# A change to a kernel

A Trainium2 kernel in raw Bass. Each change is traced through the code before it is run; then its result is given, and at the end why.

## The inputs

From the reference program:

~~~python
D_MODEL = 1024
BATCH = 1
SEQ = 256
DEPTH = 2
DEC_BATCH = 8
DEC_SEQ = 8
PAST_LEN = 1024
PAGE_SIZE = 128
N_A_LAYERS = DEPTH // 2
N_B_LAYERS = DEPTH - N_A_LAYERS
POOL_WINDOWS = (2, 4, 8, 16)
N_POOL_GROUPS = len(POOL_WINDOWS)
POOL_GROUP_DIM = D_MODEL // N_POOL_GROUPS
POOL_STATE = max(POOL_WINDOWS) - 1
N_HEADS = 16
HEAD_DIM = D_MODEL // N_HEADS
N_KV_HEADS = 4
HEADS_PER_KV = N_HEADS // N_KV_HEADS
CMP_BLOCK = 32
CMP_STRIDE = 16
CMP_HIDDEN = 2 * HEAD_DIM
SEL_BLOCK = 64
N_SEL = 16
WINDOW = 512
Q_BLOCK = 128
SEL_Q_BLOCK = 64
N_PAGED_SLOTS = 4
ROPE_THETA = 10000.0
SCALE = HEAD_DIM ** -0.5
N_GROUPS = 4
EXPERTS_PER_GROUP = 4
N_EXPERTS = N_GROUPS * EXPERTS_PER_GROUP
D_EXPERT = 512
TOP_K_INNER = 2
EPS = 1e-6
NEG = -1e30
TINY = 1e-30
BIG = 1e4
kernel_name = 'yoco_pool_nsa_hmoe_step'
~~~

The reference program's inputs, by name, type and shape:

~~~text
x_prompt: float32 [1, 256, 1024]
x_sample: float32 [8, 8, 1024]
state_pool: float32 [1, 8, 15, 1024]
cache_kv: float32 [80, 128, 4, 4, 64]
page_table: int32 [8, 8]
state_win: float32 [8, 512, 2, 4, 64]
norm_mix: float32 [2, 1024]
norm_ffn: float32 [2, 1024]
pool_w: float32 [1, 4, 256, 256]
pool_scale: float32 [1, 1024]
kv_norm: float32 [1024]
w_kv: float32 [1024, 1536]
k_norm: float32 [3, 64]
cmp_pe: float32 [2, 32, 64]
cmp_w1: float32 [2, 2048, 128]
cmp_b1: float32 [2, 128]
cmp_w2: float32 [2, 128, 64]
w_qg: float32 [1, 1024, 1072]
q_norm: float32 [1, 64]
w_o: float32 [1, 1024, 1024]
router_group: float32 [2, 1024, 4]
router_expert: float32 [2, 1024, 16]
w_gate_up: float32 [2, 16, 1024, 1024]
w_down: float32 [2, 16, 512, 1024]
~~~

## The kernel

This version passes the check below. Parts that the changes do not touch are left out, as marked.

~~~python
import math
from contextlib import ExitStack, contextmanager
import concourse.bass as bass
from concourse import mybir
F32 = mybir.dt.float32
F32R = mybir.dt.float32r
I32 = mybir.dt.int32
ALU = mybir.AluOpType
ACT = mybir.ActivationFunctionType
AX = mybir.AxisListType
P = 128
D = 1024
KD = D // P
# ... lines 14 to 33 left out
NE, NG, EPG, FE = 16, 4, 4, 512
# ... lines 35 to 76 left out
    PE = 45152
# ... lines 78 to 110 left out
        M = {}
# ... lines 112 to 121 left out
        M["ps"] = [ctx.enter_context(nc.psum_tensor(f"bank{i}", [P, 512], F32)) for i in range(8)]
# ... lines 123 to 161 left out
def const(M, name, rows=P):
    table, at, w = CONST[name]
    return M[table][0:rows, at:at + w]
def keep_streaming(nc, M, bank, n):
    for _ in range(n):
        nc.tensor.matmul(M["ps"][bank][:, 0:2 * P], const(M, "ident"), M["C"][:, 0:2 * P], start=True, stop=True)
# ... lines 168 to 239 left out
def pool_mixer(nc, I, O, M):
    A, H, XT, ps, ahead = M["A"], M["H"], M["XT"], M["ps"], M["ahead"]
# ... lines 242 to 246 left out
    S = STATE * NSEQ
    with ExitStack() as ctx:
# ... lines 249 to 256 left out
        projected, added, stored = sem("pool_projected"), sem("pool_added"), sem("pool_stored")
# ... lines 258 to 311 left out
        def _(dve):
# ... lines 313 to 328 left out
            for i, rows in enumerate(TILE_ROWS):
                for half in range(2):
# ... lines 331 to 334 left out
                    V.tensor_tensor(H[0:rows, i, cols], H[0:rows, i, cols], prod[0:rows, cols], ALU.add).then_inc(added, 1)
            dve.wait_ge(added, 2 * NT)
        @block.tensor
        def _(pe):
# ... lines 339 to 354 left out
            for i, rows in enumerate(TILE_ROWS):
                for half in range(2):
                    n = 2 * i + half
                    if n >= 4:
                        pe.wait_ge(added, n - 3)
# ... lines 360 to 375 left out
PAIRS = NE // 2
# ... lines 377 to 395 left out
def last_unit_at(layer, place):
    last = UNITS * PAIRS - 1
# ... lines 398 to 420 left out
def ffn_front(nc, I, M, R, layer):
    H, XT, ps, stat, XP = M["H"], M["XT"], M["ps"], M["stat"], R["xp"]
# ... lines 423 to 427 left out
    with ExitStack() as ctx:
# ... lines 429 to 491 left out
        def _(pe):
# ... lines 493 to 526 left out
            if layer:
                keep_streaming(nc, M, 7, 9)
# ... lines 529 to 537 left out
            if layer:
                keep_streaming(nc, M, 7, 8)
# ... lines 540 to 607 left out
def low_part(nc, dve, M, R, high, i, done):
    H, XP, stat, rows = M["H"], R["xp"], M["stat"], TILE_ROWS[i]
    if high is not None:
# ... lines 611 to 654 left out
    st.add(V.tensor_scalar(over[:, :, :], rank[:, :, :], float(CAP), None, ALU.is_ge))
    st.add(V.tensor_tensor(over[:, :, :], over[:, :, :], comb[:, :, :], ALU.mult))
    flag, count, hit = R["list"][0:1, 0:NE], R["list"][0:1, NE:2 * NE], R["route"][0:1, 0:MAXOVER * NE]
    st.add(V.tensor_scalar(flag, R["total"][0:1, :], float(CAP), None, ALU.is_gt))
    st.add(V.tensor_copy(count, flag))
    step = 1
    while step < NE:
        tmp = R["route"][0:1, MAXOVER * NE:MAXOVER * NE + NE]
        st.add(V.tensor_copy(tmp, count))
        st.add(V.tensor_tensor(count[:, step:], tmp[:, step:], tmp[:, 0:NE - step], ALU.add))
        step *= 2
    hitv = hit.rearrange("p (k e) -> p k e", k=MAXOVER)
    ranked = const(M, "experts", 1)[:, 0:MAXOVER].unsqueeze(2).broadcast_to([1, MAXOVER, NE])
    st.add(V.tensor_tensor(hitv, count.unsqueeze(1).broadcast_to([1, MAXOVER, NE]), ranked, ALU.subtract))
    st.add(V.tensor_scalar(hit, hit, 1.0, None, ALU.is_equal))
    st.add(V.tensor_tensor(hitv, hitv, flag.unsqueeze(1).broadcast_to([1, MAXOVER, NE]), ALU.mult))
    st.add(V.tensor_tensor(hitv, hitv, const(M, "experts", 1).unsqueeze(1).broadcast_to([1, MAXOVER, NE]), ALU.mult))
    ids = R["list"][0:1, 2 * NE:2 * NE + MAXOVER]
    st.add(V.tensor_reduce(ids, hitv, AX.X, ALU.add))
    st.add(V.tensor_copy(R["over"][0:1, 0:MAXOVER], ids))
    V.tensor_copy(R["over"][0:1, MAXOVER:MAXOVER + 1], count[:, NE - 1:NE]).then_inc(listed, 1)
def reach(eng, sem, value):
    if value > 0:
        eng.wait_ge(sem, value)
def moe(nc, I, O, M, R, layer):
    H, ps, XP, RW = M["H"], M["ps"], R["xp"], M["ring"]
    ident, slots = const(M, "ident"), const(M, "slots")
    unit_in, used, early_hidden = M["unit_in"], M["unit_used"], M["ahead"]
    FH = FE // 2
    NM = 2 * NT
    with ExitStack() as ctx:
        def sb(name, shape, dtype=F32):
            return ctx.enter_context(nc.sbuf_tensor(f"moe{layer}_{name}", shape, dtype))
        SG = sb("gather", [P, NT, BATCH * CAP], F32R)
        XS = piece(M, RING * 2 * D, P, KD, BATCH * CAP)
        SIL, HR = sb("silu", [P, 2, FH]), sb("hidden", [P, 2, FH])
        HT = sb("hiddenT", [P, 2, 2, P])
        ST = sb("scatter", [P, TOK], F32R)
        YP = sb("down_parts", [P, 2, 2, FE], F32R)
        WS = sb("slot_weight", [P, 2])
        sem = lambda n: new_sem(nc, M, f"moe{layer}_{n}")
        sg, gathered, xs = sem("gather_ready"), sem("rows_gathered"), sem("gatheredT_ready")
        silu, hid, hturned, ht = sem("silu_ready"), sem("hidden_ready"), sem("hidden_turned"), sem("hiddenT_ready")
        sturned, st_ready, ws = sem("scatter_turned"), sem("scatter_ready"), sem("slot_weight_ready")
        exp_in, exp_out, weighed, wchain = sem("exp_asked"), sem("exp_done"), sem("weights_ready"), sem("weights_chain")
        lowest, gT, gi = sem("later_low_ready"), M["gT"], (1, 4)[layer]
        down_half = sem("down_first_half")
        yh, yl, scattered, added = sem("down_high"), sem("down_low"), sem("scattered"), sem("added")
        ident_in = sem("ident_rounded")
        words = M["ring"][:, :, :, :].rearrange("p r a n -> p (r a n)")
        def part(at, *dims):
            n = dims[0] * dims[1]
            at += KD * TOK + Map.WQG
            return words[:, at:at + n].rearrange("p (k n) -> p k n", k=dims[0])
        GU, DN = part(0, KD, 2 * FE), part(KD * 2 * FE, NF, D)
        end = KD * 2 * FE + NF * D
        XO, SO, HO = part(end, KD, TOK), part(end + KD * TOK, NF, TOK), part(end + (KD + NF) * TOK, NF, TOK)
        x_in, w_in, turn = sem("over_x_landed"), sem("over_weights_landed"), sem("over_turn")
        o_pair, o_silu, o_hid, y_ready, y_added = (sem("over_gate_up_ready"), sem("over_silu_ready"), sem("over_hidden_ready"),
                                                   sem("over_y_ready"), sem("over_y_added"))
        DG = part(end + (KD + 2 * NF) * TOK, NT, P)
        diag, wide, normed = sem("over_scales_on_diagonal"), sem("over_scales_spread"), sem("over_x_normed")
        listed, over_done, y_stored, comb, stat = (sem("over_listed"), sem("over_done"), sem("y_stored"), R["comb_over"],
                                                   M["stat"])
        block = ctx.enter_context(nc.Block())
        def over_count(eng):
            eng.wait_ge(listed, 1)
            return eng.value_load(R["over"][0:1, MAXOVER:MAXOVER + 1], min_val=0, max_val=MAXOVER)
        def over_list(eng, n, body, before=None, behind=None):
            with eng.If(n > 0):
                if before:
                    before()
                with eng.Fori(0, MAXOVER) as k:
                    with eng.If(n > k):
                        e = eng.value_load(R["over"][0:1, bass.ds(k, 1)], min_val=0, max_val=NE - 1)
                        body(k, e)
                if behind:
                    behind()
        def landings(n):
            return 16 * (n // RING + 1)
# ... lines 735 to 741 stand in the diff
            return UNITS * (e // 2) + 4 * (e % 2) + 4
        @block.sync
        def _(sp):
            if layer == 0:
                sp.wait_ge(early_hidden.hidden, 6)
                for n in range(early_hidden.FREE + 2, RING):
                    load_unit(sp, I, M, layer, n)
                early_hidden.store(sp, M, 2, early_hidden.last.rearrange("p k n -> p (k n)"))
                for stored in early_hidden.stored[1:]:
                    sp.wait_ge(stored, 16)
                load_unit(sp, I, M, layer, early_hidden.FREE)
            for n in range(RING if layer == 0 else 0, UNITS * PAIRS):
                if layer and n in PRELOADED + EARLY:
                    continue
                reach(sp, used, n - RING + 1)
                load_unit(sp, I, M, layer, n)
            if layer == 0:
                words = RW[:, :, :, :].rearrange("p r a n -> p (r a n)")
                for c in range(3):
                    at = KD * TOK + Map.WKV + c * 4096
                    sp.wait_ge(used, last_unit_at(0, (at + 4095) // (2 * D)) + 1)
                    sp.dma_start(words[:, at:at + 4096], I["kv_columns"][c]).then_inc(M["kv_in"][c], 16)
            def load_x():
                sp.wait_ge(used, UNITS * PAIRS)
                sp.dma_start(XO[:, :, :].rearrange("p k t -> p (k t)"), M["spill"]).then_inc(x_in, 16)
            def load(k, e):
                sp.wait_ge(turn, k + 1)
                for w, src in ((GU, I["gate_up_units"]), (DN, I["down_units"])):
                    sp.dma_start(w[:, :, :].rearrange("p (u k) n -> p u (k n)", k=2),
                                 src[layer][bass.ds(e, 1)].rearrange("a u p n -> p (a u) n")).then_inc(w_in, 16)
            def over_ended():
                sp.wait_ge(over_done, 1)
            over_list(sp, over_count(sp), load, load_x, over_ended)
            if layer:
                for i, rows in enumerate(TILE_ROWS):
                    dst = O["y_prompt"][0, i * P:(i + 1) * P, :] if i < 2 else O["y_sample"].rearrange("b t d -> (b t) d")
                    sp.wait_ge(added, NM * (PAIRS - 1) + NT + i + 1)
                    sp.dma_start(dst, H[0:rows, i, :]).then_inc(y_stored, 16)
                sp.wait_ge(y_stored, 16 * NT)
        @block.tensor
        def _(pe):
            def gather(b, c):
                n = KD * b + c
                if c == 0:
                    if b:
                        pe.wait_ge(st_ready, BP * b)
                        pe.wait_ge(ws, 2 * BP * b)
                        pe.wait_ge(added, NM * (BP * b - 1))
                reach(pe, xs, n - 2)
                for part, i in ((0, 0), (1, 0), (0, 1), (1, 1), (0, 2)):
                    if c == 0 and part == 0:
                        pe.wait_ge(sg, NT * b + i + 1)
                    if n == 0 and i + part == 2:
                        pe.wait_ge(lowest, i)
# ... lines 796 to 806 stand in the diff
                    if k % 2 == 0:
                        pe.wait_ge(unit_in[n % RING], landings(n))
                    if x == 0:
                        pe.wait_ge(xs, KD * b + k + 1)
                    w = RW[:, place_of(layer, n), k % 2].rearrange("p (u g n) -> p u g n", u=2, g=2)
                    for g in range(2):
                        last = pe.matmul(ps[e % 2][g * CAP:(g + 1) * CAP, :], XS[:, k, x * CAP:(x + 1) * CAP],
# ... lines 814 to 824 stand in the diff
                for t in range(2):
                    last = pe.transpose(ps[2][:, t * P:(t + 1) * P], HR[:, e % 2, t * P:(t + 1) * P], ident)
                last.then_inc(hturned, 1)
            def turn_scatter(p):
                cols = slice((2 * p % BATCH) * CAP, (2 * p % BATCH + 2) * CAP)
                pe.wait_ge(xs, gathered_by(p))
                reach(pe, st_ready, p)
                reach(pe, ws, 2 * p)
                if p == 0:
                    pe.wait_ge(ident_in, 1)
                    pe.wait_ge(weighed, 1)
                for i, rows in enumerate(TILE_ROWS):
                    last = pe.matmul(ps[6][:, i * TURNED:i * TURNED + 2 * NE + rows], SG[0:rows, i, cols],
                                     R["parts"][0:rows, i, 0:2 * NE + rows], start=True, stop=True)
                last.then_inc(sturned, 1)
# ... lines 840 to 845 stand in the diff
                    pe.wait_ge(unit_in[(n + 1) % RING], landings(n + 1))
                    for half in range(2):
                        for c in range(2):
                            for x in range(2):
                                last = pe.matmul(ps[3 + half][x * CAP:(x + 1) * CAP, :],
                                                 HT[:, x, c, m * CAP:(m + 1) * CAP],
                                                 RW[:, place_of(layer, n + x), c, half * 512:(half + 1) * 512],
                                                 start=(m + c == 0), stop=(m + c == NF // 2))
                                if half == 1 and c == 1:
                                    last.then_inc(used, 1)
                        if half == 0 and m == NF // 2 - 1:
                            last.then_inc(down_half, 1)
            def scatter(p, m):
                t, half = step(p, m)
                rows = TILE_ROWS[t]
                if p == PAIRS - 1 and m == NT:
                    pe.wait_ge(yl, 2 * p + 2)
                if m == 0:
                    pe.wait_ge(yl, 2 * p + (2 if p < PAIRS - 1 else 1))
                    pe.wait_ge(st_ready, p + 1)
                    pe.wait_ge(xs, gathered_by(min(p + 1, PAIRS - 1)))
# ... lines 867 to 876 stand in the diff
                last.then_inc(scattered, 1)
            if layer == 0:
                early_hidden.hide(nc, pe, M, 16, 24)
# ... lines 880 to 891 stand in the diff
                scatter(PAIRS - 1, m)
            def over_expert(k, e):
                pe.wait_ge(turn, k + 1)
                pe.wait_ge(x_in, 16)
                pe.wait_ge(w_in, k * 32 + 32)
                for f in range(NF):
                    for u in range(2):
                        for c in range(KD):
                            last = pe.matmul(ps[2 * f + u][:, 0:TOK], GU[:, c, u * FE + f * P:u * FE + (f + 1) * P],
                                             XO[:, c, :], start=(c == 0), stop=(c == KD - 1))
                    last.then_inc(o_pair, 1)
                pe.wait_ge(o_hid, k * NF + NF)
                for t, rows in enumerate(TILE_ROWS):
                    for half in range(2):
                        for f in range(NF):
                            last = pe.matmul(ps[2 * t + half][0:rows, :], HO[:, f, t * P:t * P + rows],
                                             DN[:, f, half * 512:(half + 1) * 512], start=(f == 0), stop=(f == NF - 1))
                        last.then_inc(y_ready, 1)
            def spread_scales():
                pe.wait_ge(diag, NT)
                for i, rows in enumerate(TILE_ROWS):
                    last = pe.matmul(ps[7][:, i * P:i * P + rows], const(M, "ones", rows), DG[0:rows, i, 0:rows],
                                     start=True, stop=True)
                last.then_inc(wide, 1)
            over_list(pe, over_count(pe), over_expert, spread_scales)
            if layer == 0:
                keep_streaming(nc, M, 2, 3)
        @block.scalar
        def _(act):
            A = nc.scalar
            def copy_gathered(b):
                for c in range(KD):
                    n = KD * b + c
                    act.wait_ge(gathered, n + 1)
                    if c == 0 and b:
                        act.wait_ge(used, gate_up_used(BATCH * b - 1))
                    A.activation(XS[:, c, :], ps[5 + n % 3][:, 0:BATCH * CAP], ACT.Copy, scale=gT[:, gi, c:c + 1]).then_inc(xs, 1)
            def silu_of(e):
                act.wait_ge(used, gate_up_used(e))
                reach(act, hid, e - 1)
                act.activation(SIL[:, e % 2, :], ps[e % 2][:, 0:FH], ACT.Silu).then_inc(silu, 1)
            def copy_hidden(e):
                act.wait_ge(hturned, e + 1)
                if e >= 2:
                    act.wait_ge(used, UNITS * (e // 2))
                A.copy(HT[:, e % 2].rearrange("p t s -> p (t s)"), ps[2][:, 0:2 * P]).then_inc(ht, 1)
            def copy_scatter(p):
                act.wait_ge(sturned, p + 1)
                reach(act, scattered, NM * p)
                turns = ps[6][:, 0:2 * TURNED].rearrange("p (i n) -> p i n", i=2)[:, :, 2 * NE:]
                A.copy(ST[:, 0:SEQ].rearrange("p (i n) -> p i n", i=2), turns)
                A.copy(ST[:, SEQ:TOK], ps[6][:, 2 * TURNED + 2 * NE:2 * TURNED + 2 * NE + NEWTOK]).then_inc(st_ready, 1)
            def down_high(p):
                act.wait_ge(down_half, p + 1)
                act.wait_ge(ws, 2 * p + 2)
                reach(act, scattered, NM * p)
                for half in range(2):
                    if half:
                        act.wait_ge(used, UNITS * (p + 1))
                    A.activation(YP[:, half, 0, :], ps[3 + half][:, :], ACT.Copy, scale=WS[:, p % 2:p % 2 + 1])\
                        .then_inc(yh, 1)
            T = router_tables(R)
            act.wait_ge(exp_in, 1)
            act.activation(T["gsub"], T["gsub"], ACT.Exp).then_inc(exp_out, 1)
            act.wait_ge(exp_in, 2)
            act.activation(T["diff"], T["diff"], ACT.Exp).then_inc(exp_out, 1)
            if layer == 0:
                for m in range(4, 6):
                    early_hidden.copy(nc, act, M, m, early_hidden.last[:, m - 4])
            for p in range(PAIRS):
                if p % BP == 0:
                    copy_gathered(p // BP)
                silu_of(2 * p)
                silu_of(2 * p + 1)
                copy_hidden(2 * p)
                copy_hidden(2 * p + 1)
                copy_scatter(p)
                down_high(p)
            def over_expert(k, e):
                for f in range(NF):
                    act.wait_ge(o_pair, k * NF + (f + 1))
                    act.activation(SO[:, f, :], ps[2 * f][:, 0:TOK], ACT.Silu).then_inc(o_silu, 1)
            over_list(act, over_count(act), over_expert)
        @block.vector
        def _(dve):
            V = nc.vector
            def build_gather(b, i):
                if i == 0:
                    reach(dve, sturned, BP * b)
                V.tensor_tensor(SG[:, i, :].rearrange("p (r k) -> p r k", r=BATCH),
                                slots.unsqueeze(1).broadcast_to([P, BATCH, CAP]),
                                R["rank"][:, i, BATCH * b:BATCH * (b + 1)].unsqueeze(2).broadcast_to([P, BATCH, CAP]),
                                ALU.is_equal).then_inc(sg, 1)
            def hidden_of(e):
                dve.wait_ge(silu, e + 1)
                reach(dve, hturned, e - 1)
                V.tensor_tensor(HR[:, e % 2, :], SIL[:, e % 2, :], ps[e % 2][:, FH:], ALU.mult).then_inc(hid, 1)
            def slot_weights(p):
                dve.wait_ge(sturned, p + 1)
                reach(dve, yl, 2 * (p - 1))
                dve.wait_ge(st_ready, p + 1)
                for x in range(2):
                    r = slice(x * CAP, (x + 1) * CAP)
                    mine = ps[6][r, 0:NT * TURNED].rearrange("p (i n) -> p i n", i=NT)[:, :, 4 * p + 2 * x:4 * p + 2 * x + 2]
                    V.tensor_reduce(WS[r, p % 2:p % 2 + 1], mine, AX.XY, ALU.add).then_inc(ws, 1)
            def down_low(p):
                for half in range(2):
                    dve.wait_ge(yh, 2 * p + half + 1)
                    V.scalar_tensor_tensor(YP[:, half, 1, :], ps[3 + half][:, :], WS[:, p % 2:p % 2 + 1],
                                           YP[:, half, 0, :].bitcast(F32), ALU.mult, ALU.subtract).then_inc(yl, 1)
            def add_sums(p, lo, hi):
                for m in range(lo, hi):
                    t, half = step(p, m)
                    rows = TILE_ROWS[t]
                    dve.wait_ge(scattered, NM * p + m + 1)
                    hv = H[0:rows, t, half * 512:(half + 1) * 512]
                    V.tensor_tensor(hv, scatter_bank(p, m)[0:rows, :], hv, ALU.add).then_inc(added, 1)
            build_gather(0, 0)
            for i in range(1, NT):
                build_gather(0, i)
                low_part(nc, dve, M, R, None, i, lowest)
            V.tensor_copy(R["parts"][:, :, 2 * NE:], ident.unsqueeze(1).broadcast_to([P, NT, P])).then_inc(ident_in, 1)
# ... lines 1014 to 1024 stand in the diff
                        build_gather((p + 1) // BP, i)
                down_low(p)
            def over_expert(k, e):
                for f in range(NF):
                    dve.wait_ge(o_silu, k * NF + (f + 1))
                    nc.vector.tensor_tensor(HO[:, f, :], ps[2 * f + 1][:, 0:TOK], SO[:, f, :], ALU.mult).then_inc(o_hid, 1)
                for t, rows in enumerate(TILE_ROWS):
                    for half in range(2):
                        dve.wait_ge(y_ready, k * (2 * NT) + (2 * t + half + 1))
                        hv = H[0:rows, t, half * 512:(half + 1) * 512]
                        c = comb[0:rows, t, bass.ds(e, 1)]
                        nc.vector.scalar_tensor_tensor(hv, ps[2 * t + half][0:rows, :], c, hv, ALU.mult, ALU.add)\
                            .then_inc(y_added, 1)
                dve.wait_ge(y_added, k * (2 * NT) + 2 * NT)
                nc.vector.memset(SO[0:1, 0, 0:1], 0.0).then_inc(turn, 1)
            def first_turn():
                for i, rows in enumerate(TILE_ROWS):
                    nc.vector.tensor_scalar(DG[0:rows, i, :], ident[0:rows, :], stat[0:rows, 12 + i:13 + i], None, ALU.mult)\
                        .then_inc(diag, 1)
                dve.wait_ge(wide, 1)
                dve.wait_ge(x_in, 16)
                for k in range(KD):
                    nc.vector.scalar_tensor_tensor(XO[:, k, :], XO[:, k, :], gT[:, gi, k:k + 1], ps[7][:, 0:TOK], ALU.mult,
                                                   ALU.mult).then_inc(normed, 1)
                dve.wait_ge(normed, KD)
                nc.vector.memset(SO[0:1, 0, 0:1], 0.0).then_inc(turn, 1)
            n = over_count(dve)
            add_sums(PAIRS - 1, 0, NM)
            dve.wait_ge(added, NM * PAIRS)
            def last_turn():
                nc.vector.memset(SO[0:1, 0, 0:1], 0.0).then_inc(over_done, 1)
            over_list(dve, n, over_expert, first_turn, last_turn)
def view(M, at, *dims):
    n = 1
    for d in dims:
        n *= d
    names = "abcd"[:len(dims)]
    if at < Map.UPPER:
        assert at + n <= Map.UPPER
        v = M["arena"][:, KD * TOK + at:KD * TOK + at + n]
    else:
        v = M["A"][:, at - Map.UPPER:at - Map.UPPER + n]
    if len(dims) == 1:
        return v
    return v.rearrange(f"p ({' '.join(names)}) -> p {' '.join(names)}", **dict(zip(names, dims)))
def stage_attention(nc, I, O, M):
    M["weights_in"] = M["kv_in"] + [new_sem(nc, M, f"projection_weights_landed{c}") for c in range(2)]
    M["rows_stored"] = new_sem(nc, M, "projection_rows_stored")
    M["cmp_weights_in"], M["cmp_rows_in"] = new_sem(nc, M, "compression_weights_landed"), new_sem(nc, M, "chunk_rows_landed")
    M["cmp_small_in"] = new_sem(nc, M, "compression_small_landed")
    M["raw_in"] = [new_sem(nc, M, f"raw_pages_landed{s}") for s in range(2)]
    M["sequence_in"] = [new_sem(nc, M, f"sequence_landed{s}") for s in range(2)]
    M["gained"], M["rooted"] = new_sem(nc, M, "head_gains_entered"), new_sem(nc, M, "head_roots_ready")
    M["roped"] = new_sem(nc, M, "rows_roped")
    project(nc, I, O, M)
    prompt = PromptHeads(nc, M)
    samples(nc, I, O, M, prompt)
    attend_prompt(nc, I, M, prompt)
def head_batches(M, i):
    HEADS, QR = view(M, Map.HEADS, NT, 24, HD), view(M, Map.QROPE, NT, NH, HD)
    KV4, WN2 = view(M, Map.KVROWS, NT, 4, NKV * HD), view(M, Map.WINROWS, NT, 2, NKV * HD)
    rows, r = TILE_ROWS[i], slice(0, TILE_ROWS[i])
    if i < NT - 1:
        to = [view(M, at, 2, HPG, SEQ)[:, :, :, i * P:(i + 1) * P] for at in (Map.QNT, Map.QRT)]
        keys = view(M, Map.KTP, 4, SEQ)[:, :, i * P:(i + 1) * P]
    else:
        to = [view(M, at, 2, HPG, NEWTOK) for at in (Map.QSN, Map.QSR)]
        keys = view(M, Map.KTN, 4, NEWTOK)
    batches = []
    for src, at, dst in ((HEADS, 8, to[0]), (QR, 0, to[1])):
        for j in range(2):
            first = at + 2 * HPG * j
            batches.append(([src[r, i, first + 2 * h:first + 2 * h + 2, :].rearrange("p g d -> p (g d)") for h in range(HPG)],
                            rows, dst[:, j]))
    batches.append(([src[:, j * P:(j + 1) * P] for src in (KV4[r, i, 2], WN2[r, i, 0]) for j in range(2)], rows, keys))
    return batches
def rotate_heads(nc, dve, st, M, i, gained, roped):
    V, stat, r = nc.vector, M["stat"], slice(0, TILE_ROWS[i])
    rows, KW = TILE_ROWS[i], NKV * HD
    cos = const(M, "cos").rearrange("p (i d) -> p i d", i=NT)
# ... lines 1105 to 1127 left out
def project(nc, I, O, M):
    XT, XT2, ps, stat = M["XT"], view(M, Map.XT2, KD, TOK), M["ps"], M["stat"]
# ... lines 1130 to 1140 left out
    orders = [range(NC)] * (NT - 1) + [(1, 2, 0, 3, 4, 5)]
# ... lines 1142 to 1147 left out
    with ExitStack() as ctx:
# ... lines 1149 to 1193 left out
        def _(pe):
# ... lines 1195 to 1250 left out
            keep_streaming(nc, M, 7, 4)
# ... lines 1252 to 1350 left out
    W, S = view(M, Map.SEL[s] + NPAGE * 512, 4 * WIN), view(M, Map.SEL[s], NPAGE, 512)
# ... lines 1352 to 1375 left out
        self.nc, self.ps = nc, M["ps"]
# ... lines 1377 to 1425 left out
def samples(nc, I, O, M, prompt):
    ps, OT = M["ps"], sample_rows_out(M)
# ... lines 1428 to 1463 left out
    with ExitStack() as ctx:
# ... lines 1465 to 1567 left out
        def _(pe):
# ... lines 1569 to 1753 left out
            keep_streaming(nc, M, 7, 4)
# ... lines 1755 to 1764 left out
            for i in ROUNDS[1:]:
# ... lines 1766 to 1773 left out
                if i == ROUNDS[-1]:
                    keep_streaming(nc, M, 7, 5)
# ... lines 1776 to 2112 left out
def attend_prompt(nc, I, M, prompt):
    ps, OT, OTS, H, gates = M["ps"], view(M, Map.OTP, KD, SEQ), sample_rows_out(M), M["H"], M["gates"]
# ... lines 2115 to 2127 left out
    with ExitStack() as ctx:
# ... lines 2129 to 2132 left out
        product, shifted, added = sem("out_product_ready"), sem("out_product_shifted"), sem("out_product_added")
# ... lines 2134 to 2143 left out
        def _(pe):
# ... lines 2145 to 2185 left out
            for u in range(NP + 1):
# ... lines 2187 to 2193 left out
                if 9 <= u < 13:
                    if u == 9:
                        pe.wait_ge(out, NP)
                        pe.wait_ge(added, 2)
                    project(first, 0, 2 * u - 18, 3)
                    project(first, 0, 2 * u - 17, 3)
                if u >= 13:
                    if u == 13:
                        pe.wait_ge(added, 3)
# ... lines 2203 to 2218 left out
            keep_streaming(nc, M, 4, 4)
# ... lines 2220 to 2238 left out
        def _(dve):
# ... lines 2240 to 2258 left out
            def add(src, tile, rows, half):
                hv = H[0:rows, tile, half * 512:(half + 1) * 512]
                V.tensor_tensor(hv, src, hv, ALU.add).then_inc(added, 1)
# ... lines 2262 to 2347 left out
def kernel(**inputs):
# ... lines 2349 to 2370 left out
    for name in ("gate_up", "down"):
# ... lines 2372 to 2379 left out
    feed, I, O = {}, {}, {}
# ... lines 2381 to 2383 left out
        I[name] = nc.dram_tensor(f"in_{name}", a.shape, mybir.dt.from_np(a.dtype), kind="ExternalInput").ap()
# ... lines 2385 to 2389 left out
~~~

## The check

Each version is built for the chip and then run in the instruction-level simulator with its race detector on. The run must end, and the outputs must be finite and agree with the reference within bounds. A version can fail by a data race, a semaphore race, a deadlock, NaN or inf, wrong values, a read of memory that it has not written, or a refusal by the build. The simulator fills memory that was never written with NaN and refuses most reads of bytes that still belong to an earlier tile.

## Change 1, to the kernel above

~~~diff
--- before.py
+++ after.py
@@ -735,7 +735,7 @@
         def gathered_by(p):
             return KD * (p // BP + 1)
         def scatter_bank(p, m):
-            return ps[((5, 7, 5, 7, 5, 7), (5, 7, 0, 1, 5, 7))[p == PAIRS - 1][m]]
+            return ps[((3, 4, 0, 5, 7, 1), (5, 7, 0, 1, 2, 6))[p == PAIRS - 1][m]]
         def step(p, m):
             return divmod(m, 2) if p < PAIRS - 1 else (m % NT, m // NT)
         def gate_up_used(e):
@@ -796,11 +796,13 @@
                     last = pe.matmul(ps[5 + n % 3][:, 0:BATCH * CAP], XP[:, part, i, c * P:(c + 1) * P],
                                      SG[:, i, :], start=(part + i == 0), stop=(i == 2))
                 last.then_inc(gathered, 1)
-            def gate_up(e, following=None):
+            def gate_up(e):
                 b, x = e // BATCH, e % BATCH
                 reach(pe, hid, e - 1)
+                if e >= 4:
+                    pe.wait_ge(added, NM * (e // 2 - 2) + (NM if e % 2 else 3))
                 if x == 0:
-                    for c in range(2):
+                    for c in range(KD):
                         gather(b, c)
                 for k in range(KD):
                     n = gate_up_used(e) - 4 + k // 2
@@ -814,11 +816,6 @@
                                          w[:, :, g, :], start=(k == 0), stop=(k == KD - 1))
                     if k % 2:
                         last.then_inc(used, 1)
-                    if following is not None and k % 4 == 0:
-                        for m in range(2):
-                            scatter(following, k // 2 + m)
-                    if x == 0 and k + 2 < KD:
-                        gather(b, k + 2)
             def turn_hidden(e):
                 pe.wait_ge(hid, e + 1)
                 reach(pe, ht, e)
@@ -840,6 +837,8 @@
             def down(p):
                 pe.wait_ge(ht, 2 * p + 2)
                 reach(pe, yl, 2 * p)
+                if p:
+                    pe.wait_ge(added, NM * (p - 1) + 2)
                 for m in range(NF // 2):
                     n = UNITS * p + KD + 2 * m
                     pe.wait_ge(unit_in[n % RING], landings(n))
@@ -867,10 +866,6 @@
                     reach(pe, added, NM * p)
                     if p == PAIRS - 1:
                         pe.wait_ge(hid, NE)
-                if p < PAIRS - 1 and m >= 2:
-                    pe.wait_ge(added, NM * p + m - 1)
-                if p == PAIRS - 1 and m >= 4:
-                    pe.wait_ge(added, NM * p + m - 3)
                 for part in range(2):
                     last = pe.matmul(scatter_bank(p, m)[0:rows, :], ST[:, t * P:t * P + rows],
                                      YP[:, half, part, :], start=(part == 0), stop=(part == 1))
@@ -880,12 +875,15 @@
                 pe.wait_ge(early_hidden.copied, 6)
             for p in range(PAIRS):
                 gate_up(2 * p)
-                gate_up(2 * p + 1, p - 1 if p else None)
+                gate_up(2 * p + 1)
                 turn_hidden(2 * p)
                 if p:
-                    scatter(p - 1, 4)
-                    scatter(p - 1, 5)
+                    for m in range(4):
+                        scatter(p - 1, m)
                 turn_hidden(2 * p + 1)
+                if p:
+                    for m in range(4, NM):
+                        scatter(p - 1, m)
                 turn_scatter(p)
                 down(p)
             for m in range(NM):
@@ -1014,11 +1012,9 @@
             router_weights(nc, dve, M, R, exp_in, exp_out, weighed, listed, wchain)
             for p in range(PAIRS):
                 hidden_of(2 * p)
-                if p:
-                    add_sums(p - 1, 0, 4)
                 hidden_of(2 * p + 1)
                 if p:
-                    add_sums(p - 1, 4, NM)
+                    add_sums(p - 1, 0, NM)
                 slot_weights(p)
                 if (p + 1) % BP == 0 and p + 1 < PAIRS:
                     for i in range(NT):
~~~

### Trace

1. The hunks, in order:
   - `scatter_bank`: banks for p < PAIRS-1 become (3,4,0,5,7,1), and for the last pair (5,7,0,1,2,6).
   - `gate_up`: the `following` argument goes, a wait on `added` comes in for e >= 4, and all KD gathers are issued up front.
   - The interleaved scatters and the `gather(b, k + 2)` calls inside the k loop are removed.
   - `down`: a new wait `added >= NM*(p-1)+2` for p > 0.
   - `scatter`: the two per-m waits on `added` are removed.
   - PE loop: scatters m=0..3 after `turn_hidden(2p)`, m=4,5 after `turn_hidden(2p+1)`.
   - DVE loop: all six `add_sums` of p-1 come after `hidden_of(2p+1)`.

2. Banks 3 and 4 in the steady state. `down(p-1)` writes them, and ACT `down_high` and DVE `down_low` read them. `scatter(p-1, 0)` waits `yl >= 2(p-1)+2`. Each `yl` follows the matching `yh`, so both readers are finished before scatter m=0 writes bank 3. Next, `down(p)` writes banks 3 and 4 after `added >= NM*(p-1)+2`. For p=1 that is 2, which covers the adds of m=0 (bank 3) and m=1 (bank 4). Closed by that wait.

3. Bank 0. `scatter(p-1, 2)` overwrites the gate/up product of e=2p. ACT reads it in `silu_of(2p)` and DVE in `hidden_of(2p)`. The scatter follows `turn_hidden(2p)`, which waits `hid >= 2p+1`; `hid` itself waited on `silu`. Then `gate_up(2p+2)` rewrites bank 0. For e=4 the wait is `6*0 + 3 = 3`, covering m=0,1,2 of pair 0. For e=14 it is 6*5+3 = 33, covering m=2 of pair 5, the latest scattered. For e=2 no scatter has been issued. Closed.

4. Bank 1. `scatter(p-1, 5)` follows `turn_hidden(2p+1)`, which waits `hid >= 2p+2`. `gate_up(5)` waits `added >= 6` and `gate_up(15)` waits 36, which is every add of pair 5. Closed.

5. Banks 5 and 7 against gathers, which rotate through `ps[5 + n % 3]`. All eight gathers of a batch now precede the scatter of p-1 in the same trip. `scatter(p-1, 0)` waits `xs >= gathered_by(p)`, so ACT has copied all of them out. In the other direction, `gather(b, 0)` with p = BP*b waits `added >= NM*(BP*b-1)`. The latest scatter issued then is pair p-2, whose last add count is NM*(p-1), the same number. Within one batch, `reach(pe, xs, n - 2)` covers reuse at distance three. Bank 6 from `turn_scatter` is covered by `st_ready` and `ws` at c=0. Closed.

6. Do the removed per-m waits leave a bank reused within a pair? The six banks in each tuple are distinct. Across pairs, m=0 has `reach(pe, added, NM*p)`, covering every add of the previous pair. Closed inside the scatter sequence.

7. Can the new order deadlock? Take p=1.
   - PE: gate_up(2), gate_up(3), then `turn_hidden(2)` waits hid 3. DVE `hidden_of(2)` needs silu 3 and hturned 1, both available.
   - Scatter(0, 0) needs yl 2, st_ready 1 and xs; all come from trip 0.
   - `turn_hidden(3)` needs hid 4 and ht 3. `hidden_of(3)` now precedes the adds and needs hturned 2. ACT `copy_hidden(2)` needs hturned 3 and used UNITS.
   - Scatters 4 and 5 carry no waits. DVE adds 0..5 then run. `turn_scatter(1)` needs ws 2 from trip 0, and `down(1)` needs added 2.
   - ACT `copy_scatter(1)` waits scattered 6, issued before `turn_scatter(1)`, and `down_high(1)` needs ws 4.

   A batch boundary also goes round: DVE builds the next SG after `slot_weights(p)`, before PE wants it. At startup ACT waits for `exp_in` before copying. PE can issue only gathers 0 to 2 until then, while DVE's `low_part` and router work before `hidden_of(0)` does not appear to need PE's later gathers, as far as printed lines show. No cycle found.

8. The buffers read by scatter. YP is rewritten by `down_high(p)` after `scattered >= NM*p`, and ST by `copy_scatter(p)` after the same count. All six scatters of p-1 precede `turn_scatter(p)` in PE order. Closed.

9. Last pair, p = PAIRS-1 = 7, banks 5,7,0,1,2,6. Scatter m=0 waits added 42, hid 16 and st_ready 8, which frees 5, 7, 0 and 1. Bank 2 was last read by ACT `copy_hidden(15)`; `down(7)` waited `ht >= 16`. Bank 6 was read by `copy_scatter(7)` (st_ready 8) and `slot_weights(7)`. At m=3 PE waits `yl >= 16`, which follows yh, which follows `ws >= 16`, so bank 6 at m=5 is free. The entries of these writes close.

10. What touches banks 2 and 6 after the last scatter? DVE `add_sums(PAIRS - 1, 0, NM)` reads bank 2 for m=4 after `scattered >= 47`. On PE, the code after the scatters is `over_list(pe, over_count(pe), over_expert, spread_scales)` and then, in layer 0, `keep_streaming(nc, M, 2, 3)`. That helper issues three matmuls into `M["ps"][bank][:, 0:2 * P]`, here bank 2, columns 0 to 255, on all partitions. Does PE wait for the m=4 add first?
    - `over_count` waits only `listed >= 1`, given by DVE in the router work long before.
    - With count 0, the `If(n > 0)` body is skipped, with its waits on `diag` and `turn`. PE then meets no wait on `added`.
    - The last `added` wait PE made was 42; the m=4 add is number 47.

    So the overwrite of bank 2 and the DVE read of bank 2 are ordered by nothing. Previously m=4 used bank 5, and bank 2's last reader was covered by `ht`, so the streaming matmuls were safe.

11. Does a nonzero count hide this? Then `turn` follows DVE's `added >= 48`, so the m=4 add would be ordered. But the expert path itself writes bank 2 (`2 * t + half` with t=1, half=0), DVE reads it for `y_added`, and the printed code has no PE wait between that and the final streaming. A taken overflow branch in layer 0 would already leave an unordered pair in the passing version. That points to the skipped branch in layer 0, where step 10 applies in full.

12. Consequence of the unordered pair. The PSUM page of the Trainium skill says a TensorE write and a VectorE read of one bank and quadrant at once raise a collision, with no arbitration. PE queues the three matmuls directly after scatter m=5, while DVE still has the adds to do one at a time. With the race detector on, the missing edge suffices whatever the timing.

13. Remaining places: `spread_scales` writes bank 7 only after `diag`, which follows all adds. In layer 1 there is no final streaming; later work lies beyond the Block. The steady-state bank rotation is sound. The forecast is a data race on PSUM bank 2 at the end of the layer 0 expert stage, between `keep_streaming(nc, M, 2, 3)` and the add of scatter m=4 of the last pair.

Verdict before the run: it fails with a data race (chance of passing: 4 in 100).

### Result

The version failed with a data race.

~~~text
PsumBankConflict: PSUM bank conflict (core 0): DVE READ(bank2) and the earlier PE WRITE(bank2) both use PSUM bank 2, partitions 0-31, and nothing orders them: the earlier instruction is PE instruction #812 and engine DVE is only synchronized with PE instructions through #807.
Prior Instruction I-2185 :  PE Matmult out=[dt.float32@bank2_set:[[512, 128], [1, 256]]] in=[dt.float32@constants_set:[[488, 128], [1, 256]], dt.float32@constants_set:[[488, 128], [1, 128]]] start_tensor_calc=True stop_tensor_calc=True tile_size=(128, 128) tile_position=(0, 0) 
Current Instruction I-2744 : DVE TensorTensor wait:S[moe0_scattered]>=47 out=[dt.float32@residual_set+1536:[[3072, 128], [1, 512]]] in=[dt.float32@bank2_set:[[512, 128], [1, 512]], dt.float32@residual_set+1536:[[3072, 128], [1, 512]]] op=AluOpType.add  update:S[moe0_added]++1
~~~

## Trying a fix

Step 10 found this fault: I-2185 is a matmul of `keep_streaming(nc, M, 2, 3)`, and I-2744, waiting `moe0_scattered` >= 47, is the add of m=4 reading bank 2. Step 11's same slip is mended too: the filler moves to bank 6, with m=5 on bank 3.

~~~diff
--- before.py
+++ after.py
@@ -736,5 +736,5 @@
             return KD * (p // BP + 1)
         def scatter_bank(p, m):
-            return ps[((3, 4, 0, 5, 7, 1), (5, 7, 0, 1, 2, 6))[p == PAIRS - 1][m]]
+            return ps[((3, 4, 0, 5, 7, 1), (5, 7, 0, 1, 2, 3))[p == PAIRS - 1][m]]
         def step(p, m):
             return divmod(m, 2) if p < PAIRS - 1 else (m % NT, m // NT)
@@ -914,5 +914,5 @@
             over_list(pe, over_count(pe), over_expert, spread_scales)
             if layer == 0:
-                keep_streaming(nc, M, 2, 3)
+                keep_streaming(nc, M, 6, 3)
         @block.scalar
         def _(act):
~~~

Bank 6 is then last read by `copy_scatter(7)` and `slot_weights(7)`, both behind PE's waits on `st_ready` and `yl`; in the overflow path `o_hid` covers its reader. Scatter m=5 enters bank 3 after `yl >= 16` at m=3, so both readers of the down product are done. No wait is added, so no new deadlock arises. What remains is a fault in layer 1 or a later stage that the first one hid. Chance of passing: 88 in 100.

The patched version passed the check.

The pass confirms that the unordered pair on bank 2 is gone; the patched version was not run on a chip. The patch cures the fault without a new wait and keeps the change's bank rotation; it gives up bank 6 for m=5. It also mends the overflow branch by the code, since `o_hid` covers bank 6's readers there, but no run tested that hunk alone, and no output shows that branch taken.

## Why change 1 failed

The PSUM page of the Trainium skill decides the chip: a TensorE write overlapping a VectorE read of one bank and quadrant is an unarbitrated collision. Even without overlap, an early write replaces the sum that DVE is to add, so the result can be wrong. In the passing kernel m=4 used bank 5, and bank 2's last reader, `copy_hidden`, was covered by `pe.wait_ge(ht, 2 * p + 2)`.

The trace in hindsight. The forecast was right, and by the real cause. Step 10 decided it.

Step 7 rested partly on left-out router lines and an unprinted `BP`; the failing run reached the final adds of layer 0, and the patched version ran to its end, which settles the deadlock doubt for this build and these inputs.

Step 11 named a second fault, in a taken overflow branch of layer 0. The kernel before the change has it with bank 2, since `over_expert` writes that bank and PE does not wait for `y_added` before streaming. The patched version streams into bank 6, which `over_expert` uses only for a gate product, read by ACT before `o_hid` is given. The failing run does not appear to have taken the branch: the gap from #807 to #812 holds the two matmuls of m=5 and three of streaming, with no expert matmul.

To carry over. When a change moves results to another PSUM bank, look past the loop for every later write to that bank, filler matmuls included, and check that the write is ordered after the new last read, by a wait of its own or through other waits, even when a conditional block between them is skipped.
